# A change to a kernel

A Trainium2 kernel in raw Bass. Each change is traced through the code before it is run; then its result is given, and at the end why.

## The inputs

From the reference program:

~~~python
D_MODEL = 1024
BATCH = 1
SEQ = 256
DEPTH = 2
DEC_BATCH = 8
DEC_SEQ = 8
PAST_LEN = 2048
PAGE_SIZE = 128
MIX_WIDTH = D_MODEL
A_WIDTH = MIX_WIDTH // 2
B_WIDTH = MIX_WIDTH - A_WIDTH
CHUNK_A = 128
A_HEADS = 4
A_HEAD_DIM = A_WIDTH // A_HEADS
B_EXPAND = 128
B_HEADS = B_WIDTH // B_EXPAND
B_DK = B_EXPAND
B_DV = B_WIDTH // B_HEADS
B_QK = B_HEADS * B_DK
CHUNK_B = 64
IN_COLS = 2 * A_WIDTH + 2 * B_QK + 2 * B_WIDTH
SPLITS = [A_WIDTH, 2 * A_WIDTH, 2 * A_WIDTH + B_QK, 2 * A_WIDTH + 2 * B_QK, 2 * A_WIDTH + 2 * B_QK + B_WIDTH]
D_FF = 2816
N_EXPERTS = 8
TOP_K = 2
N_DENSE = (DEPTH + 1) // 2
N_MOE = DEPTH // 2
ALPHA = (2.0 * DEPTH) ** 0.25
BETA = (8.0 * DEPTH) ** -0.25
LN_EPS = 1e-5
RMS_EPS = 1e-6
kernel_name = "hymba_gmlp_hgrn2_deepnorm_adaln_moe_step"
_drawn_inputs = setup_inputs
def setup_inputs(seed: int = 0) -> dict:
    key = jax.random.key(seed)
    ks = jax.random.split(key, 32)
    def nrm(k, shape, scale):
        return jax.random.normal(k, shape, jnp.float32) * scale
    d = D_MODEL
    gate_offset = jnp.concatenate([jnp.zeros((2 * d,), jnp.float32), jnp.ones((d,), jnp.float32),
                                   jnp.zeros((2 * d,), jnp.float32), jnp.ones((d,), jnp.float32)])
    return {
        'x_prompt': nrm(ks[0], (BATCH, SEQ, d), 1.0),
        'x_sample': nrm(ks[1], (DEC_BATCH, DEC_SEQ, d), 1.0),
        'state_hgrn': nrm(ks[2], (DEPTH, DEC_BATCH, B_HEADS, B_DK, B_DV), 0.5),
        'c_prompt': nrm(ks[3], (BATCH, d), 1.0),
        'c_sample': nrm(ks[4], (DEC_BATCH, d), 1.0),
        'w_ada': nrm(ks[5], (DEPTH, d, 6 * d), 0.2 * d ** -0.5),
        'b_ada': nrm(ks[6], (DEPTH, 6 * d), 0.02) + gate_offset,
        'w_in': nrm(ks[7], (DEPTH, d, IN_COLS), d ** -0.5),
        'w_out': nrm(ks[8], (DEPTH, MIX_WIDTH, d), BETA * MIX_WIDTH ** -0.5),
        'a_ln_w': 1.0 + nrm(ks[9], (DEPTH, A_WIDTH), 0.02),
        'a_ln_b': nrm(ks[10], (DEPTH, A_WIDTH), 0.02),
        'a_ws': nrm(ks[11], (DEPTH, A_HEADS, CHUNK_A, CHUNK_A), CHUNK_A ** -0.5),
        'a_bs': 1.0 + nrm(ks[12], (DEPTH, A_HEADS, CHUNK_A), 0.02),
        'lb_logits': nrm(ks[13], (DEPTH, B_QK), 0.5),
        'b_norm_w': 1.0 + nrm(ks[14], (DEPTH, B_DV), 0.02),
        'ln1_w': 1.0 + nrm(ks[15], (DEPTH, d), 0.02),
        'ln1_b': nrm(ks[16], (DEPTH, d), 0.02),
        'ln2_w': 1.0 + nrm(ks[17], (DEPTH, d), 0.02),
        'ln2_b': nrm(ks[18], (DEPTH, d), 0.02),
        'w_ff_gate': nrm(ks[19], (N_DENSE, d, D_FF), d ** -0.5),
        'w_ff_up': nrm(ks[20], (N_DENSE, d, D_FF), d ** -0.5),
        'w_ff_down': nrm(ks[21], (N_DENSE, D_FF, d), BETA * D_FF ** -0.5),
        'w_router': nrm(ks[22], (N_MOE, d, N_EXPERTS), d ** -0.5),
        'e_gate': nrm(ks[23], (N_MOE, N_EXPERTS, d, D_FF), d ** -0.5),
        'e_up': nrm(ks[24], (N_MOE, N_EXPERTS, d, D_FF), d ** -0.5),
        'e_down': nrm(ks[25], (N_MOE, N_EXPERTS, D_FF, d), BETA * D_FF ** -0.5),
    }
def setup_inputs(seed=0):
    import zlib
    import numpy as np
    out = dict(_drawn_inputs(seed))
    spreads = {}
    factors = {'a_ln_w': 8.018, 'a_ln_b': 8.204, 'a_bs': 4.836, 'b_norm_w': 6.038}
    for name, (base, spread) in spreads.items():
        noise = np.random.default_rng([zlib.crc32(name.encode()), seed]).standard_normal(out[name].shape)
        drawn = base * np.exp(spread * noise) if base else spread * noise
        out[name] = __import__('jax').numpy.asarray(drawn.astype(out[name].dtype))
    for name, factor in factors.items():
        out[name] = (out[name] * factor).astype(out[name].dtype)
    return out
~~~

## The kernel

This version passes the check below. Parts that the changes do not touch are left out, as marked.

~~~python
from contextlib import ExitStack
import concourse.bass as bass
from concourse import mybir
ALU = mybir.AluOpType
ACT = mybir.ActivationFunctionType
AX = mybir.AxisListType
F32 = mybir.dt.float32
F32R = mybir.dt.float32r
I32 = mybir.dt.int32
P = 128
class Signal:
    def __init__(self, sem, per=1, base=0):
        self.sem, self.per, self.base = sem, per, base
    def at(self, turn, i=0):
        return turn * self.per + (self.base + i + 1)
def hybrid_trunk(nc, x_prompt, x_sample, state_hgrn, c_prompt, c_sample, w_ada, b_ada, w_in, w_out,
# ... lines 17 to 21 left out
    NB, DS = x_sample.shape[0], x_sample.shape[1]
# ... lines 23 to 33 left out
    NC = 1 + NB
# ... lines 35 to 121 left out
    with ExitStack() as ctx:
# ... lines 123 to 138 left out
        eps = sb("eps", [P, 3])
# ... lines 140 to 148 left out
        nmean = wide[:, 0:T]
# ... lines 150 to 166 left out
            S = sb("S", [P, H, T], c=c1)
# ... lines 168 to 207 left out
            before = sb("before", [P, P], c=c2)
# ... lines 209 to 231 left out
        banks = ctx.enter_context(nc.psum_tensor("bank", [P, 8, 512], F32))
        bank = [banks[:, i, :] for i in range(8)]
# ... lines 234 to 296 left out
        su_mm = signal("su_mm", H)
        st_kept = signal("st_kept", H)
        st_new = signal("st_new", H)
        mx_mm = signal("mx_mm", NT)
        mx_read = signal("mx_read", NT)
        mix_hi = signal("mix_hi", 1 + NT)
        mix_lo = signal("mix_lo", 1 + NT)
        wo_mm = signal("wo_mm", KD)
        wo_read = signal("wo_read", KD)
        z_ready = signal("z_ready", 2 * KD)
        sh_mm = signal("sh_mm", 2)
        sh_ready = signal("sh_ready", 2)
        dev_ready = signal("dev_ready", 2 * KD)
        sq_ready = signal("sq_ready", 2 * KD)
        sq_used = signal("sq_used", 2 * KD)
        stat_mm = signal("stat_mm", 2 * 3)
        stat_act = signal("stat_act", 2 * 5)
        stat_dve = signal("stat_dve", 2 * 2)
        less_mean = signal("less_mean", 2 * 3)
        xn_ready = signal("xn_ready", 8)
        y_ready = signal("y_ready")
        x_ready = signal("x_ready", 2)
        g_mm = signal("g_mm", 2)
        g_read = signal("g_read", 2)
        u_mm = signal("u_mm", 2)
        a_ready = signal("a_ready", 2)
        a_hi = signal("a_hi")
        a_lo = signal("a_lo")
        d_mm = signal("d_mm", KD)
        d_read = signal("d_read", KD)
        d_added = signal("d_added", KD)
        rt_mm = signal("rt_mm")
        rt_row = signal("rt_row")
        rt_T = signal("rt_T")
        spread_ready = signal("spread_ready", 2)
        rt_sub = signal("rt_sub")
        rt_exp = signal("rt_exp")
        sel_ready = signal("sel_ready")
        pos_mm = signal("pos_mm")
        rounds_ready = signal("rounds_ready")
        h2_T = signal("h2_T")
        h2_hi = signal("h2_hi")
        h2_lo = signal("h2_lo")
        G_ready = signal("G_ready", 2)
        posm_moved = signal("posm_moved")
        NF = KD // 2
        gx_mm = signal("gx_mm", NE // 2 * NF)
        xg_hi_ready = signal("xg_hi_ready", NE // 2 * NF)
        xg_lo_ready = signal("xg_lo_ready", NE // 2 * NF)
        w_used = signal("w_used", NR)
        e_silu = signal("e_silu", NE * NEB)
        ea_ready = signal("ea_ready", NE * NEB)
        eT_mm = signal("eT_mm", NE * NEB)
        ea_hi = signal("ea_hi", NE * NEB)
        ea_lo = signal("ea_lo", NE * NEB)
        yw_hi = signal("yw_hi", 2 * NE)
        yw_lo = signal("yw_lo", 2 * NE)
        GT_mm = signal("GT_mm", NE)
        GT_read = signal("GT_read", NE)
        wsl_ready = signal("wsl_ready", NE)
        sc_mm = signal("sc_mm", NE * KD)
        sc_read = signal("sc_read", NE * KD, base=1)
        flushed = signal("flushed", 2)
        x_added = signal("x_added", KD, base=KD)
        fin_in = signal("fin_in")
        out_T = signal("out_T", 2)
        f_var = signal("f_var")
        f_sd = signal("f_sd")
        f_scaled = signal("f_scaled")
        f_rs = signal("f_rs")
        f_by_rs = signal("f_by_rs")
        out_done = [signal(f"out_done{i}") for i in range(2 * NT)]
        outs = signal("outs")
# ... lines 370 to 376 stand in the diff
            return ap.rearrange("(k p) n -> p k n", p=P)
        def chunk_source(kind, l, c):
            if kind == "ada":
                return tiled(w_ada[l])[:, c % 2 * KD // 2:(c % 2 + 1) * KD // 2, c // 2 * 2 * CW:(c // 2 + 1) * 2 * CW]
            if kind == "win":
                return tiled(w_in[l])[:, :, c * CW:(c + 1) * CW]
            if kind == "wout":
                return tiled(w_out[l])[:, :, c * CW:(c + 1) * CW]
            if kind == "gate":
                return tiled(w_ff_gate[0])[:, :, c * CW:(c + 1) * CW]
            if kind == "up":
                return tiled(w_ff_up[0])[:, :, c * CW:(c + 1) * CW]
            return tiled(w_ff_down[0])[:, 2 * c:2 * c + 2, :]
        def slot_as(slot, kind):
            if kind == "down":
                return slot.rearrange("p (j n) -> p j n", n=D)
            return slot.rearrange("p (k n) -> p k n", n=2 * CW if kind == "ada" else CW)
        def expert_source(e, kind, b, i):
            c0, w = EB[b]
            if kind == "down":
                return tiled(e_down[0, e])[:, c0 // P + 2 * i:c0 // P + 2 * i + 2, :]
            k0, nk = i * KD // parts[b], KD // parts[b]
            return tiled((e_gate if kind == "gate" else e_up)[0, e])[:, k0:k0 + nk, c0:c0 + w]
        def expert_slot(buf, s, kind, b):
            n = D if kind == "down" else EB[b][1]
            return buf[:, s, :].rearrange("p (k n) -> p k n", n=n)
        def moe_raw(i):
            return (MOE_RAW0 + i) % RAW
        def raw_slot(s):
            if s < RAW:
                return raw[:, s, :]
            return st[:].rearrange("p a b v -> p (a b v)") if s == RAW else kdsp[:]
        @block.sync
        def _(sp):
            def load(key, s, old):
                if old and old[0] == "ada":
                    sp.wait_ge(ada_used.sem, old[1] + 1)
                elif old:
                    sp.wait_ge(lo_ready.sem, old[1] + 1)
                what = ("ada",) + divmod(key[1], NADA) if key[0] == "ada" else split_keys[key[1]]
                sp.dma_start(slot_as(raw_slot(s), what[0]), chunk_source(*what)).then_inc(raw_in[s].sem, 16)
            sp.dma_start(crow[0:1, :], c_prompt).then_inc(crow_in.sem, 16)
            sp.dma_start(crow[1:NC, :], c_sample).then_inc(crow_in.sem, 16)
            for n in range(4):
                load(*loads[n])
            sp.dma_start(xtok[:, 0:2, :], x_prompt[0].rearrange("(t p) d -> p t d", p=P)).then_inc(x_in.sem, 16)
            sp.dma_start(xtok[0:TS, 2, :], x_sample.rearrange("b s d -> (b s) d")).then_inc(x_in.sem, 16)
            for l in range(DEPTH):
                for src, r0 in ((b_ada, V_ADA), (ln1_w, V_LN1W), (ln1_b, V_LN1B), (ln2_w, V_LN2W),
                                (ln2_b, V_LN2B), (lb_logits, V_LB), (b_norm_w, V_BN)):
                    n = src.shape[1] // P
                    sp.dma_start(vrow[r0:r0 + n, l, :], src[l].rearrange("(r p) -> r p", p=P)).then_inc(rows_in.sem, 16)
            sp.dma_start(w_rt[:], tiled(w_router[0])).then_inc(rows_in.sem, 16)
            for n in range(4, len(loads)):
                load(*loads[n])
            def expert_load(i, before_it):
                e, kind, b, part = MOE_ORDER[i]
                s = moe_raw(i)
                sp.wait_ge(lo_ready.sem, before_it)
                sp.dma_start(expert_slot(raw, s, kind, b), expert_source(e, kind, b, part)).then_inc(raw_in[s].sem, 16)
            def experts(rd):
                for i in range(RAW, NR + RAW):
                    expert_load(i % NR, rd * NR + (NSPLIT + i - RAW + 1))
            for i in range(RAW):
                expert_load(i, NSPLIT + i - RAW + 1)
            sp.wait_ge(rounds_ready.sem, 1)
            rounds = sp.value_load(rounds_i[0:1, 0:1], min_val=1, max_val=NT)
            with sp.Fori(0, rounds) as rd:
                experts(rd)
            for n, (half, t) in enumerate((half, t) for half in range(2) for t in range(NT)):
                t0, nt = TILES[t]
                cols = slice(D // 2 * half, D // 2 * (half + 1))
# ... lines 449 to 455 left out
        def _(pool):
# ... lines 457 to 494 left out
            link(pool.memset(eps[:, 0:1], LN_EPS))
            link(pool.memset(eps[:, 2:3], 32.0 * 32.0 * LN_EPS))
            pool.memset(eps[:, 1:2], RMS_EPS).then_inc(consts.sem, 1)
            def minus_mean(l, i):
                pool.wait_ge(stat_act.sem, stat_act.at(l, 5 * i + MEAN_COPIED))
# ... lines 500 to 558 left out
            link(pool.tensor_tensor(ln_rows[:, 0, 0:1], eps[:, 0:1], eps[:, 1:2], ALU.add))
# ... lines 560 to 603 left out
        def _(pe):
# ... lines 605 to 647 left out
                parts_ = [(split_chunk(("win", l, WIN_ORDER[w])), w, m) for w in range(2) for m in range(2)]
                for kk in range(KD):
                    if kk % 2 == 0:
                        pe.wait_ge(h_lo.sem, h_lo.at(l, kk // 2))
                    for (wh, wl), w, m in parts_:
                        cols = slice(m * P, (m + 1) * P)
                        last = split_mm(bank[1 + 2 * w + m][:, 0:T], act_hi[:, kk, :], act_lo[:, kk, :],
                                        wh[:, kk, cols], wl[:, kk, cols], kk == 0, kk == KD - 1)
                        if kk == KD - 1:
                            last.then_inc(proj.sem, 1)
                    ada_group(l, 0, kk)
                    if l and kk in (2, 3, 4):
                        ada(NALL - 5 + kk, turn=False)
                    if l and kk in (5, 7):
                        ada_turn()
                ada_group(l, 1, 0)
                if l:
                    ada_turn()
                n_proj[0] += 4
            def win(l, w):
                wh, wl = split_chunk(("win", l, WIN_ORDER[w]))
                tok = WIN_ORDER[w] // 2 in (1, 4)
                for m in range(NT if tok else 2):
                    pe.wait_ge(proj_read.sem, n_proj[0] - 1)
                    b = proj_bank(n_proj[0])
                    for kk in range(KD):
                        if tok:
                            t0, n = TILES[m]
                            last = split_mm(b[0:n, 0:CW], act_hi[:, kk, t0:t0 + n], act_lo[:, kk, t0:t0 + n],
                                            wh[:, kk, :], wl[:, kk, :], kk == 0, kk == KD - 1, w_moves=True)
                        else:
                            cols = slice(m * P, (m + 1) * P)
                            last = split_mm(b[:, 0:T], act_hi[:, kk, :], act_lo[:, kk, :],
                                            wh[:, kk, cols], wl[:, kk, cols], kk == 0, kk == KD - 1)
                    last.then_inc(proj.sem, 1)
                    n_proj[0] += 1
                    ada_group(l, w, m)
                    if (l, w, m) == (0, NWIN - 1, 0):
                        ada_turn()
            def level(l, i):
                if i < NL - 1:
                    pe.wait_ge(Z_ready.sem, Z_ready.at(l, i))
                if i:
                    pe.wait_ge(P_read.sem, P_read.at(l, i - 1))
                a, b = (Z, Z) if i < NL - 1 else (k, q)
                small = i == NL - 1 or LEVELS[i] < DS
                for t, t0, n in VTILES[:3 if small else 2]:
                    for h in range(H):
                        last = pe.matmul(bank[3 + t][0:n, h * P:h * P + n], a[:, h, t0:t0 + n], b[:, h, t0:t0 + n],
                                         start=True, stop=True)
                last.then_inc(lvl_done.sem, 1)
            def shift(l, i):
                pe.wait_ge(z_ready.sem, z_ready.at(l, KD * i))
                pe.matmul(sum_banks(i)[0][:, 0:T], ones[:], xT[:, 0, :], start=True, stop=True).then_inc(sh_mm.sem, 1)
            def pair_sums(l, i, m):
                a = sum_banks(i)[0]
                if m == 0:
                    pe.wait_ge(sh_ready.sem, sh_ready.at(l, i))
                pe.wait_ge(dev_ready.sem, dev_ready.at(l, KD * i + m + 1))
                pe.wait_ge(sq_ready.sem, sq_ready.at(l, KD * i + m + 1))
                first, end = m == 0, m == KD - 2
                for j in range(2):
                    pe.matmul(a[32 * j:32 * j + 32, 0:T], ones[:, 0:32], xT[:, m + j, :], start=first, stop=end)
                for j in range(2):
                    last = pe.matmul(a[64 + 32 * j:96 + 32 * j, 0:T], ones[:, 0:32], lnx[:, j, :], start=first, stop=end)
                    last.then_inc(sq_used.sem, 1)
            def statistics(l, i):
                a, b = sum_banks(i)
                pe.wait_ge(stat_act.sem, stat_act.at(l, 5 * i + SUMS_COPIED))
                for c, rs in ((a, slice(0, 64)), (b, slice(64, 128))):
                    for j in range(4):
                        last = pe.matmul(c[32 * j:32 * j + 32, 0:TQ], ones[rs, 0:32], lnx[rs, 0, TQ * j:TQ * (j + 1)],
                                         start=True, stop=True)
                last.then_inc(stat_mm.sem, 1)
                pe.matmul(bank[3][:, 0:T], ones[0:64, :], lnx[0:64, 0, :], start=True, stop=True).then_inc(stat_mm.sem, 1)
            def spread_root(l, i):
                pe.wait_ge(stat_dve.sem, stat_dve.at(l, 2 * i + INVERSE))
                for j in range(4):
                    js = slice(32 * j, 32 * j + 32)
                    last = pe.matmul(bank[1 + j][:, 512 - TQ:512], ones[js, :], nmean[js, 0:TQ],
                                     start=True, stop=True)
                last.then_inc(stat_mm.sem, 1)
            def turn_x(n):
                t, t0, nt = VTILES[n // 2]
                if n == 0:
                    pe.wait_ge(x_in.sem, 16 * 2)
                if n >= 2:
                    pe.wait_ge(first_read.sem, n)
                for kk in range(4):
                    f0 = (4 * (n % 2) + kk) * P
                    last = pe.transpose(bank[1 + n % 2][:, kk * nt:(kk + 1) * nt], xtok[0:nt, t, f0:f0 + P],
                                        ident[0:nt, 0:nt])
                last.then_inc(first_T.sem, 1)
            pe.wait_ge(consts.sem, 1)
            pe.wait_ge(crow_silu.sem, 1)
            for kk in range(KD):
                last = pe.transpose(bank[3][:, kk * NC:(kk + 1) * NC], crow[:, kk * P:(kk + 1) * P], ident[0:NC, 0:NC])
            last.then_inc(first_T.sem, 1)
            pe.wait_ge(first_read.sem, 1)
            for i in range(ADA_A):
                ada(i)
                if 3 <= i < 6:
                    turn_x(2 * (i - 3))
                    turn_x(2 * (i - 3) + 1)
                if i == 5:
                    pe.wait_ge(rows_in.sem, 16 * NROWS)
                    for l in range(DEPTH):
                        last = pe.transpose(bank[4][:, l * NV:(l + 1) * NV], vrow[:, l, :], ident[0:NV, 0:NV])
                    last.then_inc(first_T.sem, 1)
            ada_turn()
            for l in range(DEPTH):
                for w in range(NWIN):
                    if w == 0:
                        win_first(l)
                    elif w > 1:
                        win(l, w)
                    if w == 2:
                        pe.wait_ge(prep_in.sem, 16 * 4 * (l + 1))
                        if l:
                            pe.wait_ge(ada_sum.sem, NALL // 2)
                        for h in range(H):
                            last = pe.transpose(bank[7][:, h * P:(h + 1) * P], ws[:, h, :], ident[:])
                        last.then_inc(ws_T.sem, 1)
                    if w == 4:
                        pe.wait_ge(ws_masked.sem, l + 1)
                        for h in range(H):
                            last = pe.matmul(bank[7][0:TS, h * TS:(h + 1) * TS], rep8[:],
                                             wsT[0:DS, h, 0:DS].unsqueeze(1).to_broadcast([DS, NB, DS]),
                                             start=True, stop=True)
                        last.then_inc(ws_T.sem, 1)
                    if w > NWIN - NL:
                        level(l, w - (NWIN - NL) - 1)
                pe.wait_ge(vn_ready.sem, vn_ready.at(l))
                pe.wait_ge(ws_read.sem, ws_read.at(l, 1))
                for t, t0, n in VTILES:
                    if t == 2:
                        pe.wait_ge(proj_read.sem, proj_read.at(l, NEV - 1))
                    b = bank[(6, 7, 1)[t]]
                    bias = bsr[:] if t < 2 else bsr[:, :, 0:DS].unsqueeze(2).to_broadcast([1, H, NB, DS])
                    pe.matmul(b[:, 0:H * n], ones[0:1, :], bias, start=True, stop=False)
                    for h in range(H):
                        last = pe.matmul(b[:, h * n:(h + 1) * n], vtok[0:n, t, h * P:(h + 1) * P],
                                         wsT[:, h, :] if t < 2 else wsS[:, h, :], start=False, stop=(h == H - 1))
                    last.then_inc(mx_mm.sem, 1)
                    if t == 0:
                        level(l, NL - 1)
                pe.wait_ge(qk_ready.sem, qk_ready.at(l))
                for t, t0, n in VTILES:
                    for h in range(H):
                        last = pe.transpose(bank[3 + t][0:n, h * P:(h + 1) * P], k[:, h, t0:t0 + n], ident[:])
                    last.then_inc(kd_T.sem, 1)
                pe.wait_ge(kd_ready.sem, kd_ready.at(l, 2))
# ... lines 800 to 1102 left out
                            scatter(rd, e - 1, 6 * (b - 1) + 1)
                        if parts[b] == 2:
                            gate_up(rd, e, "up", b, 1)
                        if b == 1 and e:
                            scatter(rd, e - 1, 2)
                        if b == 2:
                            token_map(rd, e)
                        if b < NEB - 1:
                            down(rd, e, b - 1, 0)
                            if b == 1 and e:
                                scatter(rd, e - 1, 3)
                            down(rd, e, b - 1, 1)
                            if b == 1 and e:
                                scatter(rd, e - 1, 4)
                down(rd, NE - 1, NEB - 2, 0)
                down(rd, NE - 1, NEB - 2, 1)
                turn(rd, NE - 1, NEB - 1)
                down(rd, NE - 1, NEB - 1, 0)
                for m in range(KD):
                    scatter(rd, NE - 1, m)
            pe.wait_ge(rounds_ready.sem, 1)
            rounds = pe.value_load(rounds_i[0:1, 0:1], min_val=1, max_val=NT)
            with pe.Fori(0, rounds) as rd:
                experts(rd)
            def turn_out(m, t):
                _, t0, n = VTILES[t]
                half, kk = divmod(m, 4)
                last = pe.transpose(bank[OUT_BANK[NT * half + t]][0:n, kk * P:(kk + 1) * P], xT[:, m, t0:t0 + n], ident[:])
                if kk == 3:
                    last.then_inc(out_T.sem, 1)
            for m in range(KD):
                pe.wait_ge(x_added.sem, rounds * KD + (m + 1))
                for t in range(2 if m in (4, 5) else NT):
                    turn_out(m, t)
                if m == 5:
                    turn_out(4, 2)
                    turn_out(5, 2)
        @block.scalar
        def _(act):
            links = [0]
            def link(ins):
                links[0] += 1
                ins.then_inc(act_link.sem, 1)
                act.wait_ge(act_link.sem, links[0])
            done = [0]
            def make_hi(upto):
                while done[0] <= min(upto, NSPLIT - 1):
                    i = done[0]
                    slot = loaded(act, ("w", i))
                    if i >= SPL:
                        act.wait_ge(*chunk_end(split_keys[i - SPL]))
                    act.activation(w_hi[:, i % SPL, :], slot, ACT.Copy).then_inc(hi_ready.sem, 1)
                    done[0] += 1
            def ada_rows(i):
                p, half = divmod(i, 2)
                if half == 0:
                    return
                act.wait_ge(ada_used.sem, i + 1)
                if p:
                    act.wait_ge(ada_T.sem, p)
                act.activation(ada_wide(p), bank[ada_bank(p)][:, :], ACT.Copy).then_inc(ada_row.sem, 1)
            def squares(l, i, m):
                if m == 0:
                    act.wait_ge(sh_mm.sem, sh_mm.at(l, i))
                    act.activation(lnx[:, 2, :], sum_banks(i)[0][:, 0:T], ACT.Copy, scale=1.0 / P).then_inc(sh_ready.sem, 1)
                    act.activation(warm[:], eps[:, 0:1], ACT.Sqrt)
                act.wait_ge(dev_ready.sem, dev_ready.at(l, KD * i + m))
                if m >= 2:
                    act.wait_ge(sq_used.sem, sq_used.at(l, KD * i + m - 2))
                act.activation(lnx[:, m % 2, :], xT[:, m, :], ACT.Square).then_inc(sq_ready.sem, 1)
            def deviation(l, i):
                a = sum_banks(i)[0]
                act.wait_ge(sq_used.sem, sq_used.at(l, KD * i + KD - 1))
# ... lines 1176 to 1185 stand in the diff
                half, t = H2[i]
                act.wait_ge(h2_T.sem, i + 1)
                act.activation(tok_hi[:, t, 512 * half:512 * half + 512], bank[1 + i % 4][:, :], ACT.Copy).then_inc(h2_hi.sem, 1)
            def modulated(l, i, out):
                sh, sc = 3 * KD * i, 3 * KD * i + KD
                for a in range(4):
                    if (l, i) == (0, 0):
                        act.wait_ge(mod_read.sem, mod_read.at(0, 0))
                    else:
                        act.wait_ge(xn_ready.sem, xn_ready.at(l if i else l - 1, 4 * (1 - i) + a))
                    if i and a == 0:
                        act.wait_ge(sp_out.sem, 16 * (l + 1))
                        act.wait_ge(cv_out.sem, 32 * (l + 1))
                        for s_ in st_out:
                            act.wait_ge(s_.sem, 16 * (l + 1))
                    for kk in (2 * a, 2 * a + 1):
                        last = act.activation(out[:, kk, 0:TP], xT[:, kk, 0:TP], ACT.Identity, scale=modT[:, sc + kk, 0:1],
                                              bias=modT[:, sh + kk, 0:1])
                    last.then_inc(hp_ready.sem, 1)
                    if (l, i) != (DEPTH - 1, 1):
                        ks = slice(2 * a, 2 * a + 2)
                        act.wait_ge(hp_ready.sem, hp_ready.at(l, 4 * i + a))
                        act.wait_ge(hs_ready.sem, hs_ready.at(l, 4 * i + a))
                        act.activation(act_hi[:, ks, :], out[:, ks, :], ACT.Copy).then_inc(h_hi.sem, 1)
                        if (l, i, a) == (0, 0, 0):
                            make_hi(1)
                    elif a >= 2:
                        tokens_high(a - 2)
            def expert_hi(rd, first, upto):
                for i in range(first, min(upto, NR - 1) + 1):
                    s = moe_raw(i)
                    act.wait_ge(raw_in[s].sem, rd * (16 * NR // RAW) + 16 * (RAW_USES[s] + i // RAW + 1))
                    if i >= SPL:
                        act.wait_ge(w_used.sem, w_used.at(rd, i - SPL))
                    act.activation(w_hi[:, (NSPLIT + i) % SPL, :], raw[:, s, :], ACT.Copy).then_inc(hi_ready.sem, 1)
            act.wait_ge(crow_in.sem, 16 * 2)
            act.activation(crow[:], crow[:], ACT.Silu).then_inc(crow_silu.sem, 1)
            for i in range(6):
                ada_rows(i)
            act.wait_ge(vec_ready.sem, 1)
            act.activation(lt[:, 2:4, :], lt[:, 0:2, :], ACT.Exp).then_inc(lt_exp.sem, 1)
            ada_rows(6)
            ada_rows(7)
            make_hi(0)
            evs = [0]
            for l in range(DEPTH):
                modulated(l, 0, hmix)
                if l:
                    for i in range(NEARLY + LATE, NALL):
                        ada_rows(i)
                base = split_index[("win", l, WIN_ORDER[0])]
                for w in range(NWIN):
                    make_hi(min(base + w + 2, base + NWIN - 1))
                    what, half = WIN_ORDER[w] // 2, WIN_ORDER[w] % 2
                    for i in [j for kk in range(KD) for j in group_ada.get((0, kk), [])] if (l, w) == (0, 0) else []:
                        ada_rows(i)
                    for m in range(NT if what in (1, 4) else 2):
                        act.wait_ge(proj.sem, evs[0] + 1)
                        b = bank[1 + evs[0] % NEV if evs[0] % NEV < 4 else 1 + evs[0] % 2]
                        evs[0] += 1
                        if what in (1, 4):
                            t0, n = TILES[m]
                            dst = (vtok if what == 1 else itok)[0:n, m, half * CW:(half + 1) * CW]
                            src, func = b[0:n, 0:CW], ACT.Gelu if what == 1 else ACT.Copy
                        else:
                            t = 2 * half + m
                            dst = {0: ug[:, t, :], 2: q[:, t, :], 3: fe[:, t, :], 5: ug[:, H + t, :]}[what]
                            src = b[:, 0:T]
                            func = {0: ACT.Gelu, 2: ACT.Silu, 3: ACT.Sigmoid, 5: ACT.Silu}[what]
                        act.activation(dst, src, func).then_inc(proj_read.sem, 1)
                        for i in group_ada.get((w, m), []) if l == 0 and w > 1 else []:
                            ada_rows(i)
                    if w == 1:
# ... lines 1259 to 1274 left out
                    if w == 9:
                        act.wait_ge(v_var.sem, v_var.at(l))
                        act.activation(vmv[:, :, 2], vmv[:, :, 1], ACT.Sqrt, bias=eps[:, 0:1]).then_inc(v_sd.sem, 1)
# ... lines 1278 to 1291 left out
                def root(i):
# ... lines 1293 to 1295 left out
                    act.activation(ms[0:n, ts, :], ms[0:n, ts, :], ACT.Sqrt, scale=1.0 / P, bias=eps[0:n, 1:2]).then_inc(osd_ready.sem, 1)
# ... lines 1297 to 1300 left out
                def keep_state(h):
                    act.wait_ge(qs_mm.sem, qs_mm.at(l, h))
                    for b in range(NB):
                        c0 = TP + (b + 1) * DS - 1
                        last = act.activation(states[h][:, b, :], states[h][:, b, :], ACT.Copy, scale=fe[:, h, c0:c0 + 1])
# ... lines 1306 to 1378 left out
            def weighted(rd, e):
# ... lines 1380 to 1382 left out
                for half in range(2):
                    act.activation(y_hi[:, 512 * half:512 * half + 512], bank[5 + half][:, :], ACT.Copy,
                                   scale=wslot[:, e:e + 1]).then_inc(yw_hi.sem, 1)
# ... lines 1386 to 1415 left out
                        if parts[b] == 2:
                            used(rd, e, "gate", b, 1)
                        silu(rd, e, b)
                        used(rd, e, "up", b, 0)
                        if parts[b] == 2:
                            used(rd, e, "up", b, 1)
                        if b == 2:
                            act.wait_ge(GT_mm.sem, GT_mm.at(rd, e))
                            if e:
                                act.wait_ge(sc_mm.sem, sc_mm.at(rd, KD * e - 1))
                            act.activation(GT[:, 0:TP].rearrange("p (t n) -> p t n", n=P),
                                           bank[0][:, 0:2 * MW].rearrange("p (t n) -> p t n", n=MW)[:, :, 0:P], ACT.Copy)
                            act.activation(GT[:, TP:T], bank[0][:, 2 * MW + P - TS:2 * MW + P], ACT.Copy).then_inc(GT_read.sem, 1)
                        if b < NEB - 1:
                            used(rd, e, "down", b - 1, 0)
                            used(rd, e, "down", b - 1, 1)
                used(rd, NE - 1, "down", NEB - 2, 0)
                used(rd, NE - 1, "down", NEB - 2, 1)
                turned(rd, NE - 1, NEB - 1)
                used(rd, NE - 1, "down", NEB - 1, 0)
                weighted(rd, NE - 1)
            act.wait_ge(rounds_ready.sem, 1)
            rounds = act.value_load(rounds_i[0:1, 0:1], min_val=1, max_val=NT)
            with act.Fori(0, rounds) as rd:
                experts(rd)
            act.activation(warm[:], eps[:, 0:1], ACT.Sqrt)
            act.wait_ge(f_var.sem, 1)
            act.activation(fmv[:, :, 2], fmv[:, :, 1], ACT.Sqrt, bias=eps[:, 0:1]).then_inc(f_sd.sem, 1)
            act.wait_ge(f_rs.sem, 1)
            for n in POOL_OUT:
                half, t = H2[n]
                nt = VTILES[t][2]
                cols = slice(512 * half, 512 * half + 512)
                act.wait_ge(f_scaled.sem, n + 1)
                act.activation(xtok[0:nt, t, cols], xtok[0:nt, t, cols], ACT.Copy, scale=fmv[0:nt, t, 3:4]).then_inc(f_by_rs.sem, 1)
        @block.vector
        def _(dve):
            links = [0]
            def link(ins):
                links[0] += 1
                ins.then_inc(dve_link.sem, 1)
                dve.wait_ge(dve_link.sem, links[0])
            done = [0]
            def make_lo(upto):
                while done[0] <= min(upto, NSPLIT - 1):
                    i = done[0]
                    dve.wait_ge(hi_ready.sem, i + 1)
                    dve.tensor_tensor(w_lo[:, i % SPL, :], raw_slot(landed["w", i][0]),
                                      w_hi[:, i % SPL, :].bitcast(F32), ALU.subtract).then_inc(lo_ready.sem, 1)
                    done[0] += 1
            def expert_lo(rd, first, upto):
                for i in range(first, min(upto, NR - 1) + 1):
                    s, r = moe_raw(i), (NSPLIT + i) % SPL
                    dve.wait_ge(hi_ready.sem, rd * NR + (NSPLIT + i + 1))
                    dve.tensor_tensor(w_lo[:, r, :], raw[:, s, :], w_hi[:, r, :].bitcast(F32),
                                      ALU.subtract).then_inc(lo_ready.sem, 1)
            def per_seq(m0, n=KD):
                return modT[:, m0:m0 + n, 1:NC].unsqueeze(3).to_broadcast([P, n, NB, DS])
            def samples(ap):
                return ap.rearrange("p k (b s) -> p k b s", s=DS)
            def center(l, i, m):
                if m == 0:
                    dve.wait_ge(sh_ready.sem, sh_ready.at(l, i))
                dve.wait_ge(z_ready.sem, z_ready.at(l, KD * i + m))
                dve.tensor_tensor(xT[:, m, :], xT[:, m, :], lnx[:, 2, :], ALU.subtract).then_inc(dev_ready.sem, 1)
            def quarter(row, a):
                return row.unsqueeze(1).to_broadcast([P, 2, T])
            def minus_mean(l, i, a):
                ks = slice(2 * a, 2 * a + 2)
                link(dve.tensor_tensor(xT[:, ks, :], xT[:, ks, :], quarter(lnx[:, 3, :], a), ALU.subtract))
            def deviation(l, i):
                dve.wait_ge(dev_ready.sem, dev_ready.at(l, KD * i + KD - 1))
                dve.wait_ge(stat_act.sem, stat_act.at(l, 5 * i + MEAN_SQUARED))
# ... lines 1489 to 1498 stand in the diff
                if a:
                    dve.wait_ge(less_mean.sem, less_mean.at(l, 3 * i + a - 1))
                dve.tensor_tensor(xT[:, ks, :], xT[:, ks, :], quarter(nmean[:], a), ALU.mult).then_inc(xn_ready.sem, 1)
                dve.wait_ge(xn_ready.sem, xn_ready.at(l, 4 * i + a))
            def modulate(l, i, out):
                sh, sc = 3 * KD * i, 3 * KD * i + KD
                def low(a):
                    ks = slice(2 * a, 2 * a + 2)
                    dve.wait_ge(h_hi.sem, h_hi.at(l, 4 * i + a))
                    dve.tensor_tensor(act_lo[:, ks, :], out[:, ks, :], act_hi[:, ks, :].bitcast(F32),
                                      ALU.subtract).then_inc(h_lo.sem, 1)
                if i:
                    dve.wait_ge(sp_out.sem, 16 * (l + 1))
                    for s_ in st_out:
                        dve.wait_ge(s_.sem, 16 * (l + 1))
                for a in range(4):
                    ks = slice(2 * a, 2 * a + 2)
                    if (l, i) != (0, 0):
                        normalise(l if i else l - 1, 1 - i, a)
                    link(dve.tensor_tensor(samples(out[:, ks, TP:T]), samples(xT[:, ks, TP:T]), per_seq(sc + 2 * a, 2), ALU.mult))
                    dve.tensor_tensor(samples(out[:, ks, TP:T]), samples(out[:, ks, TP:T]), per_seq(sh + 2 * a, 2),
                                      ALU.add).then_inc(hs_ready.sem, 1)
                    if (l, i) == (0, 0) and a < 2:
                        make_lo(a)
                    if a and (l, i) != (DEPTH - 1, 1):
                        low(a - 1)
                if (l, i) != (DEPTH - 1, 1):
                    low(3)
                if (l, i) == (DEPTH - 1, 1):
                    return
                dve.wait_ge(hp_ready.sem, hp_ready.at(l, 4 * i + 3))
                if (l, i) == (0, 0):
                    return
                src, w0 = (l, 0) if i else (l - 1, 2 * KD)
                for kk in range(KD):
                    last = dve.tensor_scalar(xT[:, kk, :], xT[:, kk, :], lnA[:, src, w0 + kk:w0 + kk + 1],
                                             lnA[:, src, w0 + KD + kk:w0 + KD + kk + 1], ALU.mult, ALU.add)
                last.then_inc(x_ready.sem, 1)
                dve.wait_ge(x_ready.sem, x_ready.at(src, 1 - i))
            def modulation(l, part):
                a, b = (0, 2 * KD) if part == 0 else (2 * KD, NM)
                dve.wait_ge(ada_sum.sem, l * (NADA // 2) + b * P // (2 * CW))
                bias = vecT[:, l, V_ADA + a:V_ADA + b].unsqueeze(2).to_broadcast([P, b - a, NC])
                link(dve.tensor_tensor(modT[:, a:b, :], bank[0][:, a * NC:b * NC].rearrange("p (m c) -> p m c", c=NC), bias, ALU.add))
                sc = 4 * KD if part else KD
                ins = dve.tensor_scalar(modT[:, sc:sc + KD, :], modT[:, sc:sc + KD, :], 1.0, None, ALU.add)
                if (l, part) != (0, 0):
                    link(ins)
                    src, w0 = (l, V_LN1W) if part else (l - 1, V_LN2W)
                    w, b = (vecT[:, src, w0 + KD * j:w0 + KD * (j + 1)].unsqueeze(2).to_broadcast([P, KD, NC]) for j in range(2))
                    scale, shift = modT[:, sc:sc + KD, :], modT[:, sc - KD:sc, :]
                    link(dve.tensor_tensor(fold[:], scale, b, ALU.mult))
                    link(dve.tensor_tensor(shift, shift, fold[:], ALU.add))
                    ins = dve.tensor_tensor(scale, scale, w, ALU.mult)
                ins.then_inc(mod_read.sem, 1)
                dve.wait_ge(mod_read.sem, mod_read.at(l, part))
            def add_gated(m, b, gt, ready, read):
                dve.scalar_tensor_tensor(xT[:, m, 0:TP], b[:, 0:TP], modT[:, gt + m, 0:1], xT[:, m, 0:TP], ALU.mult, ALU.add)
                tmp = nmean[:, m % 2 * TS:(m % 2 + 1) * TS]
                dve.tensor_tensor(tmp.rearrange("p (b s) -> p b s", s=DS), b[:, TP:T].rearrange("p (b s) -> p b s", s=DS),
                                  modT[:, gt + m, 1:NC].unsqueeze(2).to_broadcast([P, NB, DS]), ALU.mult).then_inc(*read)
                dve.wait_ge(*ready)
                return dve.tensor_tensor(xT[:, m, TP:T], xT[:, m, TP:T], tmp, ALU.add)
            def ada_sums(p):
                c = p % (NADA // 2)
                dve.wait_ge(ada_T.sem, p + 1)
                dve.tensor_reduce(bank[0][:, 4 * NC * c:4 * NC * (c + 1)].rearrange("p (m c) -> p m c", c=NC),
                                  bank[ada_bank(p)][:, :].rearrange("p (m g c) -> p m c g", m=4, g=4)[:, :, 0:NC, :],
                                  AX.X, ALU.add).then_inc(ada_sum.sem, 1)
            def ada_turned(l, w):
                groups = [(w, m) for m in range(KD)] if l == 0 else []
                for p in [i // 2 - 1 for g in groups for i in group_ada.get(g, []) if i % 2 == 0 and i > ADA_A]:
                    ada_sums(p)
# ... lines 1572 to 1594 left out
            link(dve.reciprocal(lt[:, 5, :], lt[:, 5, :]))
# ... lines 1596 to 1600 left out
            for l in range(DEPTH):
# ... lines 1602 to 1617 left out
                for w in range(NWIN):
# ... lines 1619 to 1679 left out
                    if w == 9:
                        dve.wait_ge(v_sd.sem, v_sd.at(l))
                        link(dve.reciprocal(vmv[:, :, 3], vmv[:, :, 2]))
# ... lines 1683 to 1725 left out
                def inverse(i):
# ... lines 1727 to 1729 left out
                    link(dve.reciprocal(rs[0:n, ts, 0:H], ms[0:n, ts, :]))
# ... lines 1731 to 1896 left out
            link(dve.reciprocal(red[:, 2, :], red[:, 1, :]))
# ... lines 1898 to 1900 left out
            link(dve.reciprocal(red[:, 4, :], red[:, 3, :]))
# ... lines 1902 to 2063 left out
            for i, (half, t) in enumerate(H2):
# ... lines 2065 to 2068 left out
                if i == 0:
                    dve.wait_ge(f_sd.sem, 1)
                    dve.reciprocal(fmv[:, :, 3], fmv[:, :, 2]).then_inc(f_rs.sem, 1)
# ... lines 2072 to 2102 left out
~~~

## The check

Each version is built for the chip and then run in the instruction-level simulator with its race detector on. The run must end, and the outputs must be finite and agree with the reference within bounds. A version can fail by a data race, a semaphore race, a deadlock, NaN or inf, wrong values, a read of memory that it has not written, or a refusal by the build. The simulator fills memory that was never written with NaN and refuses most reads of bytes that still belong to an earlier tile.

## Change 1, to the kernel above

~~~diff
--- before.py
+++ after.py
@@ -370,7 +370,7 @@
         TQ = T // 4
         LN_SUM = 1.0 / (32.0 * D)
         QUARTER_SUMS, MEAN_SUMS, ROOT_ROWS = range(3)
-        SUMS_COPIED, MEAN_SQUARED, MEAN_COPIED, ROOTED, ROOT_COPIED = range(5)
+        SUMS_COPIED, MEAN_SQUARED, ROOTED, MEAN_COPIED, ROOT_COPIED = range(5)
         VARIANCE, INVERSE = range(2)
         block = ctx.enter_context(nc.Block())
         def tiled(ap):
@@ -1176,10 +1176,10 @@
                 act.activation(lnx[:, 0, :], a[:, 0:T], ACT.Copy).then_inc(stat_act.sem, 1)
                 act.wait_ge(stat_mm.sem, stat_mm.at(l, 3 * i + QUARTER_SUMS))
                 act.activation(lnx[:, 2, 0:TQ], a[:, 0:TQ], ACT.Square, scale=LN_SUM).then_inc(stat_act.sem, 1)
+                act.wait_ge(stat_dve.sem, stat_dve.at(l, 2 * i + VARIANCE))
+                act.activation(nmean[:, 0:TQ], nmean[:, 0:TQ], ACT.Sqrt, scale=32.0 * 32.0, bias=eps[:, 2:3]).then_inc(stat_act.sem, 1)
                 act.wait_ge(stat_mm.sem, stat_mm.at(l, 3 * i + MEAN_SUMS))
                 act.activation(lnx[:, 3, :], bank[3][:, 0:T], ACT.Copy, scale=LN_SUM).then_inc(stat_act.sem, 1)
-                act.wait_ge(stat_dve.sem, stat_dve.at(l, 2 * i + VARIANCE))
-                act.activation(nmean[:, 0:TQ], nmean[:, 0:TQ], ACT.Sqrt, scale=32.0 * 32.0, bias=eps[:, 2:3]).then_inc(stat_act.sem, 1)
                 act.wait_ge(stat_mm.sem, stat_mm.at(l, 3 * i + ROOT_ROWS))
                 act.activation(nmean.rearrange("p (j t) -> p j t", j=4), banks[:, 1:5, 512 - TQ:512], ACT.Copy).then_inc(stat_act.sem, 1)
             def tokens_high(i):
@@ -1489,10 +1489,10 @@
                 dve.wait_ge(stat_mm.sem, stat_mm.at(l, 3 * i + QUARTER_SUMS))
                 dve.scalar_tensor_tensor(nmean[:, 0:TQ], sum_banks(i)[1][:, 0:TQ], LN_SUM, lnx[:, 2, 0:TQ], ALU.mult,
                                          ALU.subtract).then_inc(stat_dve.sem, 1)
+                dve.wait_ge(stat_act.sem, stat_act.at(l, 5 * i + ROOTED))
+                dve.reciprocal(nmean[:, 0:TQ], nmean[:, 0:TQ]).then_inc(stat_dve.sem, 1)
                 dve.wait_ge(stat_act.sem, stat_act.at(l, 5 * i + MEAN_COPIED))
                 minus_mean(l, i, 0)
-                dve.wait_ge(stat_act.sem, stat_act.at(l, 5 * i + ROOTED))
-                dve.reciprocal(nmean[:, 0:TQ], nmean[:, 0:TQ]).then_inc(stat_dve.sem, 1)
                 dve.wait_ge(stat_act.sem, stat_act.at(l, 5 * i + ROOT_COPIED))
             def normalise(l, i, a):
                 ks = slice(2 * a, 2 * a + 2)
~~~

### Trace

1. The diff, hunk by hunk.
 - Hunk 1: the enumeration becomes `SUMS_COPIED, MEAN_SQUARED, ROOTED, MEAN_COPIED, ROOT_COPIED`, so ROOTED goes from 3 to 2 and MEAN_COPIED from 2 to 3.
 - Hunk 2 (ScalarE `deviation`): the Sqrt on `nmean[:, 0:TQ]`, with its wait on `stat_dve` VARIANCE, moves ahead of the copy of `bank[3]` into `lnx[:, 3, :]`.
 - Hunk 3 (VectorE `deviation`): the wait on ROOTED and the reciprocal of `nmean[:, 0:TQ]` move ahead of the wait on MEAN_COPIED and `minus_mean(l, i, 0)`.

2. Index values. `at(turn, i)` gives `turn * per + base + i + 1`, and `stat_act` has 2*5 per layer. For l=0, i=0 the increments in code order are: sums copy 1, square 2, Sqrt 3, mean copy 4, root copy 5. The waits become ROOTED 3, MEAN_COPIED 4, ROOT_COPIED 5. For l=0, i=1 they are 8, 9, 10; for l=1, i=0 they are 13, 14, 15. The enumeration agrees with the new order. VARIANCE and INVERSE on `stat_dve` stay 1 and 2, and the VectorE order is still variance, then reciprocal.

3. Other users of the names. Pool's `minus_mean` waits `stat_act.at(l, 5 * i + MEAN_COPIED)`, now 4, which the mean copy raises. PE's `statistics` uses SUMS_COPIED, still 1. PE's `spread_root` uses INVERSE, still 2. All go by name, so none keeps the old number in the printed lines.

4. Can the waits form a cycle? ScalarE: after Square it waits `stat_dve` >= 1. VectorE raises that after MEAN_SQUARED (2) and QUARTER_SUMS (`stat_mm` 1), both already given. ScalarE then runs Sqrt, count 3. VectorE wakes at 3, runs the reciprocal, `stat_dve` 2. ScalarE waits `stat_mm` 2, raised by PE's `bank[3]` matmul, issued in `statistics` right after the quarter sums with no further wait. It copies, count 4, then waits `stat_mm` 3 from `spread_root`, which needs `stat_dve` 2. VectorE's wait for 4 precedes `minus_mean`, which nothing in this chain before count 5 requires. Every wait has its increment earlier. The chain closes.

5. Does the earlier reciprocal let PE run `spread_root` too soon? It writes `bank[1 + j][:, 512 - TQ:512]`, j = 0..3, so banks 1 to 4. With T = 256 + 64 = 320, TQ = 80, columns 432:512. One of these is `bank[3]`, which ScalarE reads at columns 0:320 for the mean copy. Formerly ScalarE's Sqrt followed the mean copy, so ROOTED, hence INVERSE, hence `spread_root`, came after that read. Now what orders PE's third group after the mean copy?

6. Trace it. PE issues the `bank[3]` matmul (`stat_mm` 2) and then `pe.wait_ge(stat_dve.sem, ...INVERSE)`. The reciprocal waits only `stat_act` 3, the Sqrt. The mean copy is count 4, issued after the Sqrt on ScalarE, and needs `stat_mm` 2, which probably arrived long before. So after the Sqrt ends, ScalarE begins reading `bank[3]`, all 128 partitions, 320 columns, while VectorE takes the 80-column reciprocal and PE then writes `bank[3][:, 432:512]`. No wait in the printed PE code names MEAN_COPIED. The bytes are disjoint columns, but the bank is one, and so are all four quadrants.

7. Does that count as a fault? The Trainium skill's PSUM page says any two engines among TensorE write and ScalarE read on one bank and quadrant at once collide, disjoint columns included, and asks for a guard by bank. By the skill's ScalarE formula the copy takes about 186 + 0.833*320, near 450 ns. A VectorE fp32 reciprocal of 80 columns takes roughly (80 + 150)/0.96, near 240 ns, plus semaphores; j=2, the third matmul, then hits `bank[3]`. An overlap is plausible, and the accesses are unordered in any case.

8. Remaining places. `start=True` in `spread_root` clears written bits of `bank[3]`, not data, so the mean values survive. `nmean[:, 0:TQ]`: the Sqrt follows the variance by `stat_dve` 1, the reciprocal follows the Sqrt by count 3. The root copy overwrites `nmean` after `stat_mm` 3, hence after PE's read. `minus_mean` on VectorE reads `lnx[:, 3, :]` and writes `xT`, after count 4. `lnx[:, 3, :]` has its writer before each printed reader. These close. The code that issues `statistics` and `spread_root` is among omitted lines; an interposed wait there is not shown.

9. Weighing. Values and counters hold, and no deadlock is seen. The one fault met is PE's write to `bank[3]` against ScalarE's read of `bank[3]`, an order that formerly came through ROOTED and is now gone. The forecast is a PSUM bank conflict reported as a data race.

Verdict before the run: it fails with a data race (chance of passing: 12 in 100).

### Result

The version failed with a data race.

~~~text
PsumBankConflict: PSUM bank conflict (core 0): PE WRITE(bank) and the earlier Activation READ(bank) both use PSUM bank 3, partitions 0-31, and nothing orders them: the earlier instruction is Activation instruction #149 and engine PE is only synchronized with Activation instructions through #148.
Prior Instruction I-11948 : ACT Activation wait:S[stat_mm]>=2 out=[dt.float32@lnx_set+960:[[1280, 128], [1, 320]]] in=[dt.float32@bank_set+1536:[[4096, 128], [1, 320]], 0, 0.000030517578125, 0] func=ActivationFunctionType.Copy  update:S[stat_act]++1
Current Instruction I-3120 :  PE Matmult out=[dt.float32@bank_set+1968:[[4096, 128], [1, 80]]] in=[dt.float32@wide_set+32768:[[512, 32], [1, 80]], dt.float32@ones_set+8192:[[128, 32], [1, 128]]] start_tensor_calc=True stop_tensor_calc=True tile_size=(32, 128) tile_position=(64, 0) 
~~~

## Trying a fix

Steps 5 and 6 already found this fault: I-11948 is the mean copy out of `bank[3]` (offset 1536), and I-3120 is `spread_root` at j=2 (1968 = 1536 + 432). PE must wait for MEAN_COPIED there; ScalarE's and VectorE's new order can then stay.

~~~diff
--- before.py
+++ after.py
@@ -723,4 +723,5 @@
             def spread_root(l, i):
                 pe.wait_ge(stat_dve.sem, stat_dve.at(l, 2 * i + INVERSE))
+                pe.wait_ge(stat_act.sem, stat_act.at(l, 5 * i + MEAN_COPIED))
                 for j in range(4):
                     js = slice(32 * j, 32 * j + 32)
~~~

The wait for `stat_act` count 4 puts all four matmuls of `spread_root` after the read of `bank[3]`. After the Sqrt, which INVERSE already covers, the mean copy needs only `stat_mm` 2, which PE raises earlier in `statistics`, so no cycle arises. Count 5 follows `stat_mm` 3, hence PE's new wait, so that increment should not race with it. A second order lost among omitted lines is the remaining risk, and looks small. Chance of passing: 92 in 100.

The patched version passed the check.

The pass confirms that the new wait orders `spread_root` behind the mean copy and that it brings no deadlock; the patched version was not run on a chip. The patch cures the fault and keeps the change's order on ScalarE and VectorE. It gives up a permitted overlap: the matmuls for j = 0 and 1 wait too, though `bank[3]` belongs to j = 2. The wait could stand just before that matmul; that placement was not run.

## Why change 1 failed

The Trainium skill's PSUM page decides it: two engines' accesses to one bank and quadrant need an order, disjoint columns included. Before the change the Sqrt stood behind the mean copy on ScalarE, so ROOTED, and through it INVERSE, covered that read. A chip could be harmed too: the page measured such TensorE-write and ScalarE-read collisions with error 1004 and wrong reads; whether the two overlap here was not run.

The trace in hindsight. The forecast was right, and by the real cause. Step 6 decided it: "No wait in the printed PE code names MEAN_COPIED", with step 5 giving the order formerly inherited through ROOTED.

Step 7's times are estimates, and the verdict does not need them. Step 8's remark on an interposed wait rested on left-out lines; the failing run's message settles it, since PE was synchronized only through the instruction before the copy.

To carry over. When a change reorders instructions on one engine, check for each waiter on an increment that now fires earlier which other accesses that increment used to cover, those to one PSUM bank and quadrant at disjoint columns included.
